# A change to a kernel

A Trainium2 kernel in Tile. Each change is traced through the code before it is run; then its result is given, and at the end why.

## The inputs

From the reference program:

~~~python
D_MODEL = 1024
BATCH = 1
SEQ = 2048
DEPTH = 1
CONV_CH = D_MODEL // 4
CONV_GROUPS = 4
CONV_WIDTH = 31
RET_VDIM = 64
RET_KDIM = RET_VDIM // 2
RET_HEADS = (3 * D_MODEL // 8) // RET_VDIM
RET_CHUNK = 128
ATT_HDIM = 64
ATT_HEADS = (3 * D_MODEL // 8) // ATT_HDIM
DILATED_BRANCHES = ((128, 1), (512, 4), (2048, 16))
ATT_BLOCK = 128
N_BUCKETS = 32
MAX_DISTANCE = 2048
D_FF = 4 * D_MODEL
EPS = 1e-6
ROPE_BASE = 10000.0
NEG_INF = -1e30
RET_W = RET_HEADS * RET_VDIM
ATT_W = ATT_HEADS * ATT_HDIM
MIX_W = CONV_CH + RET_W + ATT_W
IN_SIZES = (2 * CONV_CH, RET_HEADS * RET_KDIM, RET_HEADS * RET_KDIM, RET_W, RET_W, ATT_W, ATT_W, ATT_W)
IN_W = sum(IN_SIZES)
IN_SPLITS = [sum(IN_SIZES[:i + 1]) for i in range(len(IN_SIZES) - 1)]
kernel_name = "hybrid_conv_retention_dilated_attn"
F32 = jnp.float32
_drawn_inputs = setup_inputs
def setup_inputs(seed: int = 0) -> dict:
    key = jax.random.key(seed)
    ks = jax.random.split(key, 15)
    nrm = lambda k, shape: jax.random.normal(k, shape, F32)
    return {
        "x": nrm(ks[0], (BATCH, SEQ, D_MODEL)),
        "norm1_g": 1.0 + 0.02 * nrm(ks[1], (DEPTH, D_MODEL)),
        "w_in": nrm(ks[2], (DEPTH, D_MODEL, IN_W)) * D_MODEL ** -0.5,
        "conv_w": nrm(ks[3], (DEPTH, CONV_WIDTH, CONV_CH)) * CONV_WIDTH ** -0.5,
        "conv_b": 0.02 * nrm(ks[4], (DEPTH, CONV_CH)),
        "conv_g": 1.0 + 0.02 * nrm(ks[5], (DEPTH, CONV_CH)),
        "ret_g": 1.0 + 0.02 * nrm(ks[6], (DEPTH, RET_W)),
        "q_g": 1.0 + 0.02 * nrm(ks[7], (DEPTH, ATT_HDIM)),
        "k_g": 1.0 + 0.02 * nrm(ks[8], (DEPTH, ATT_HDIM)),
        "w_out": nrm(ks[9], (DEPTH, MIX_W, D_MODEL)) * MIX_W ** -0.5,
        "norm2_g": 1.0 + 0.02 * nrm(ks[10], (DEPTH, D_MODEL)),
        "w_ff1": nrm(ks[11], (DEPTH, D_MODEL, D_FF)) * D_MODEL ** -0.5,
        "w_ff2": nrm(ks[12], (DEPTH, D_FF, D_MODEL)) * D_FF ** -0.5,
        "rel_bias": 0.1 * nrm(ks[13], (N_BUCKETS, ATT_HEADS)),
    }
def setup_inputs(seed=0):
    import zlib
    import numpy as np
    out = dict(_drawn_inputs(seed))
    spreads = {}
    factors = {'norm1_g': 3.174,
     'conv_b': 19.315,
     'conv_g': 60.84,
     'ret_g': 7.328,
     'q_g': 8.0,
     'k_g': 8.0,
     'norm2_g': 10.65,
     'rel_bias': 23.417}
    for name, (base, spread) in spreads.items():
        noise = np.random.default_rng([zlib.crc32(name.encode()), seed]).standard_normal(out[name].shape)
        drawn = base * np.exp(spread * noise) if base else spread * noise
        out[name] = __import__('jax').numpy.asarray(drawn.astype(out[name].dtype))
    for name, factor in factors.items():
        out[name] = (out[name] * factor).astype(out[name].dtype)
    return out
~~~

## The kernel

This version passes the check below. Parts that the changes do not touch are left out, as marked.

~~~python
import math
from contextlib import ExitStack
import numpy as np
import concourse.bass as bass
from concourse import mybir
from concourse._compat import with_exitstack
F32 = mybir.dt.float32
F32R = mybir.dt.float32r
I32 = mybir.dt.int32
AF = mybir.ActivationFunctionType
ALU = mybir.AluOpType
AX = mybir.AxisListType
PSUM = bass.MemoryType.PSUM
DRAM = bass.MemoryType.DRAM
P = 128
D = 1024
KT = D // P
S = 2048
NT = S // P
FF = 4096
NF = FF // P
CONV = 256
TAPS = 31
HEADS = 6
W3 = 384
EPS = 1e-6
DILS = (1, 4, 16)
BIG = 1e30
TW = 384
HALF = 1024
GRP = 2
CH = 512
@with_exitstack
def kernel_body(ctx, tc, x, xT, w_in, g1, g2, conv_w, conv_b, conv_g, ret_g, qk_g,
                             w_out, w_ff1, w_ff2, rel_bias, ident_c, bands_c, rope_c, decay_c,
                             causal_c, groups_c, outT):
    nc = tc.nc
    const = ctx.enter_context(tc.tile_pool(name="const", bufs=1))
    small = ctx.enter_context(tc.tile_pool(name="small", bufs=4))
    dram = ctx.enter_context(tc.tile_pool(name="dram", bufs=1, space=DRAM))
    qkT_d = [dram.tile([P, 2, S], F32, name=f"qkT_d{p}") for p in range(3)]
    v_d = dram.tile([S, W3], F32, name="v_d")
    o_d = [[dram.tile([S, 132], F32, name=f"o_d{b}_{p}") for p in range(3)] for b in range(3)]
    mix_d = [[dram.tile([P, HALF], F32, name=f"mix_d{k}_{h}") for h in range(2)] for k in range(KT)]
    band_d = dram.tile([HEADS * 3, P * TW], F32, name="band_d")
    def load_const(src, shape, name):
        t = const.tile(shape, F32, name=name)
        nc.sync.dma_start(out=t[:], in_=src)
        return t
    ident = load_const(ident_c, [P, P], "ident")
    ones = const.tile([P, 1], F32, name="ones")
    nc.vector.memset(ones[:], 1.0)
    g1t = load_const(g1, [P, KT], "g1t")
    rstd = const.tile([P, NT], F32, name="rstd")
    rhalf = const.tile([P, NT], F32, name="rhalf")
    def rsqrt(y, x, n):
        b = small.tile([P, n], I32, tag=f"nb{n}", name="nb")
        t = small.tile([P, n], F32, tag=f"nt{n}", name="nt")
        nc.vector.tensor_scalar(out=b[:], in0=x.bitcast(I32), scalar1=1, scalar2=None,
                                op0=ALU.logical_shift_right)
        nc.vector.tensor_scalar(out=y.bitcast(I32), in0=b[:], scalar1=-1, scalar2=0x5F3759DF,
                                op0=ALU.mult, op1=ALU.add)
        for _ in range(3):
            nc.vector.tensor_tensor(out=t[:], in0=y, in1=x, op=ALU.mult)
            nc.vector.scalar_tensor_tensor(out=t[:], in0=t[:], scalar=-0.5, in1=y,
                                           op0=ALU.mult, op1=ALU.mult)
            nc.vector.scalar_tensor_tensor(out=y, in0=t[:], scalar=1.5, in1=y,
                                           op0=ALU.add, op1=ALU.mult)
    def bc(ap, shape, axis):
        return ap.unsqueeze(axis).to_broadcast(shape)
    psA = ctx.enter_context(tc.tile_pool(name="psA", bufs=2, space=PSUM))
    mixers = ExitStack()
    consA = mixers.enter_context(tc.tile_pool(name="consA", bufs=1))
    hp = mixers.enter_context(tc.tile_pool(name="hp", bufs=6))
    xp = mixers.enter_context(tc.tile_pool(name="xp", bufs=2))
    wp = mixers.enter_context(tc.tile_pool(name="wp", bufs=48))
    wsp = mixers.enter_context(tc.tile_pool(name="wsp", bufs=6))
    def load_a(src, shape, name):
        t = consA.tile(shape, F32, name=name)
        nc.sync.dma_start(out=t[:], in_=src)
        return t
    def split_weights(c0, n, pool, tag, stage):
        hi, lo = [], []
        for k in range(KT):
            a = pool.tile([P, n], F32R, tag=tag, name=f"whi{c0}_{k}")
            b = pool.tile([P, n], F32R, tag=tag, name=f"wlo{c0}_{k}")
            raw = stage.tile([P, n], F32, tag="raw" + tag, name=f"wraw{c0}_{k}")
            nc.sync.dma_start(out=raw[:], in_=w_in[k * P:(k + 1) * P, c0:c0 + n])
            nc.scalar.activation(out=a[:], in_=raw[:], func=AF.Copy, scale=g1t[:, k:k + 1])
            nc.vector.scalar_tensor_tensor(out=b[:], in0=raw[:], scalar=g1t[:, k:k + 1],
                                           in1=a[:].bitcast(F32), op0=ALU.mult, op1=ALU.subtract)
            hi.append(a)
            lo.append(b)
        return hi, lo
    xsrc = xT.rearrange("(k p) t -> p k t", p=P)
    def load_x(i):
        xs = xp.tile([P, KT, P], F32, tag="xs", name="xs")
        nc.sync.dma_start(out=xs[:], in_=xsrc[:, :, P * i:P * (i + 1)])
        return xs
    def load_xn(i):
        xn = cvp.tile([P, D], F32, tag="xn", name="xn")
        nc.sync.dma_start(out=xn[:], in_=x[i * P:(i + 1) * P, :])
        return xn
    def split_x(xs):
        hh = hp.tile([P, KT, P], F32R, tag="h", name="hh")
        hl = hp.tile([P, KT, P], F32R, tag="h", name="hl")
        nc.scalar.activation(out=hh[:], in_=xs[:], func=AF.Copy)
        nc.vector.tensor_tensor(out=hl[:], in0=xs[:], in1=hh[:].bitcast(F32), op=ALU.subtract)
        return hh, hl
    def gemm(ps, hs, ws):
        hh, hl = hs
        wh, wl = ws
        for k in range(KT):
            for m, (a, b) in enumerate(((hh, wh), (hh, wl), (hl, wh))):
                nc.tensor.matmul(ps, a[:, k, :], b[k][:], start=(k == 0 and m == 0), stop=(k == KT - 1 and m == 2))
    first = ExitStack()
    cvw = first.enter_context(tc.tile_pool(name="cvw", bufs=16))
    cvs = first.enter_context(tc.tile_pool(name="cvs", bufs=4))
    qkp = first.enter_context(tc.tile_pool(name="qkp", bufs=2))
    conv = ExitStack()
    cvp = conv.enter_context(tc.tile_pool(name="cvp", bufs=2, side="right"))
    cv1 = conv.enter_context(tc.tile_pool(name="cv1", bufs=1, side="right"))
    def bias_bands():
        rb = cv1.tile([33, HEADS], F32, name="rb")
        nc.vector.memset(rb[:], 1.0)
        nc.sync.dma_start(out=rb[0:32, :], in_=rel_bias)
        for b in range(3):
            bands = qkp.tile([33, TW], F32, tag="raw", name="bands", bufs=4)
            nc.sync.dma_start(out=bands[:], in_=bands_c[:, b, :])
            for h in range(HEADS):
                pb = psA.tile([P, 512], F32, tag="pt", name="pb")
                nc.tensor.matmul(pb[:, :TW], rb[:, h:h + 1].to_broadcast([33, P]), bands[:],
                                 start=True, stop=True)
                bt = qkp.tile([P, TW], F32, tag="raw", name="bt", bufs=4)
                nc.scalar.activation(out=bt[:], in_=pb[:, :TW], func=AF.Copy)
                nc.sync.dma_start(out=band_d[h * 3 + b].rearrange("(q w) -> q w", w=TW), in_=bt[:])
    x_first = [load_x(0)]
    w_conv = split_weights(0, 2 * CONV, cvw, "cw", cvs)
    xn_first = [load_xn(0)]
    x_first.append(load_x(1))
    xn_first.append(load_xn(1))
    w_att = [split_weights(1664 + g * W3, W3, wp, "w", wsp) for g in range(3)]
    bias_bands()
    cwt = cv1.tile([P, 2, TAPS], F32, name="cwt")
    nc.sync.dma_start(out=cwt[:], in_=conv_w)
    cbt = cv1.tile([P, 2], F32, name="cbt")
    nc.sync.dma_start(out=cbt[:], in_=conv_b)
    cgh = cv1.tile([P, 2], F32, name="cgh")
    nc.sync.dma_start(out=cgh[:], in_=conv_g)
    nc.vector.tensor_scalar(out=cgh[:], in0=cgh[:], scalar1=0.5, scalar2=None, op0=ALU.mult)
    grp = cv1.tile([P, 2], F32, name="grp")
    nc.sync.dma_start(out=grp[:], in_=groups_c[:, 0:2])
    cbufs = []
    gq = cv1.tile([P, 64], F32, name="gq")
    gk = cv1.tile([P, 64], F32, name="gk")
    nc.sync.dma_start(out=gk[:], in_=qk_g[1])
    nc.sync.dma_start(out=gq[:], in_=qk_g[0])
    nc.vector.scalar_tensor_tensor(out=gq[:], in0=gq[:], scalar=-0.125, in1=gk[:],
                                   op0=ALU.mult, op1=ALU.mult)
    def conv_chunk(c):
        cbuf = cbufs[c]
        accs = [cvp.tile([P, CH], F32, tag=f"acc{j}", name=f"acc{j}", bufs=1) for j in range(2)]
        for w in range(TAPS):
            for j in range(2):
                src = cbuf[:, j, w:w + CH]
                if w == 0:
                    nc.vector.tensor_scalar(out=accs[j][:], in0=src, scalar1=cwt[:, j, 0:1],
                                            scalar2=cbt[:, j:j + 1], op0=ALU.mult, op1=ALU.add)
                else:
                    nc.vector.scalar_tensor_tensor(out=accs[j][:], in0=src, scalar=cwt[:, j, w:w + 1],
                                                   in1=accs[j][:], op0=ALU.mult, op1=ALU.add)
            if w % 3 == 2:
                yield
        pm = psA.tile([P, 512], F32, tag="o", name="pm")
        for j in range(2):
            sq = cvp.tile([P, CH], F32, tag="sqc", name="sqc", bufs=1)
            nc.scalar.activation(out=sq[:], in_=accs[j][:], func=AF.Square)
            for q in range(4):
                nc.tensor.matmul(pm[:, (j * 4 + q) * 2:(j * 4 + q) * 2 + 2], sq[:, q * P:(q + 1) * P],
                                 grp[:], start=True, stop=True)
        ms = small.tile([P, 16], F32, tag="msc", name="msc")
        nc.vector.tensor_scalar(out=ms[:], in0=pm[:, 0:16], scalar1=EPS, scalar2=None, op0=ALU.add)
        rc = small.tile([P, 16], F32, tag="rc", name="rc")
        rsqrt(rc[:], ms[:], 16)
        yield
        for j in range(2):
            pr = psA.tile([P, 512], F32, tag="pt", name="pr")
            for q in range(4):
                for g in range(2):
                    cc = (j * 4 + q) * 2 + g
                    nc.tensor.matmul(pr[g * 64:(g + 1) * 64, q * P:(q + 1) * P],
                                     rc[:, cc:cc + 1].to_broadcast([P, 64]), ident[:],
                                     start=True, stop=True)
            hn = accs[j]
            nc.vector.scalar_tensor_tensor(out=hn[:], in0=accs[j][:], scalar=cgh[:, j:j + 1], in1=pr[:],
                                           op0=ALU.mult, op1=ALU.mult)
            th = cvp.tile([P, CH], F32, tag="thc", name="thc", bufs=1)
            nc.scalar.activation(out=th[:], in_=hn[:], func=AF.Tanh)
            nc.vector.scalar_tensor_tensor(out=th[:], in0=th[:], scalar=1.0, in1=hn[:],
                                           op0=ALU.add, op1=ALU.mult)
            nc.sync.dma_start(out=mix_d[j][c // 2][:, (c % 2) * CH:(c % 2 + 1) * CH], in_=th[:])
        yield
    def conv_part(i):
        xs = x_first[i] if i < 2 else load_x(i)
        hs = split_x(xs)
        xn = xn_first[i] if i < 2 else load_xn(i)
        ms = small.tile([P, 1], F32, tag="ms1", name="ms")
        nc.scalar.activation(out=xn[:], in_=xn[:], func=AF.Square, accum_out=ms[:])
        nc.vector.tensor_scalar(out=ms[:], in0=ms[:], scalar1=1.0 / D, scalar2=EPS, op0=ALU.mult, op1=ALU.add)
        rsqrt(rstd[:, i:i + 1], ms[:], 1)
        nc.vector.tensor_scalar(out=rhalf[:, i:i + 1], in0=rstd[:, i:i + 1], scalar1=0.5, scalar2=None,
                                op0=ALU.mult)
        ps = psA.tile([P, 512], F32, tag="mm", name="ps")
        gemm(ps[:], hs, w_conv)
        aa = cvp.tile([P, CONV], F32, tag="aa", name="aa")
        nc.scalar.activation(out=aa[:], in_=ps[:, 0:CONV], func=AF.Copy, scale=rhalf[:, i:i + 1])
        th = cvp.tile([P, CONV], F32, tag="th", name="th")
        nc.scalar.activation(out=th[:], in_=ps[:, CONV:2 * CONV], func=AF.Tanh, scale=rhalf[:, i:i + 1])
        nc.vector.scalar_tensor_tensor(out=aa[:], in0=th[:], scalar=1.0, in1=aa[:],
                                       op0=ALU.add, op1=ALU.mult)
        pt = psA.tile([P, 512], F32, tag="pt", name="ptc")
        for j in range(2):
            nc.tensor.transpose(pt[:, j * P:(j + 1) * P], aa[:, j * P:(j + 1) * P], ident[:])
        if i % 4 == 0:
            cbuf = cvp.tile([P, 2, TAPS - 1 + CH], F32, tag="cbuf", name="cbuf")
            if i == 0:
                nc.vector.memset(cbuf[:, :, 0:TAPS - 1], 0.0)
            else:
                nc.gpsimd.tensor_copy(out=cbuf[:, :, 0:TAPS - 1], in_=cbufs[-1][:, :, CH:CH + TAPS - 1])
            cbufs.append(cbuf)
        t0 = TAPS - 1 + (i % 4) * P
        nc.scalar.activation(out=cbufs[-1][:, :, t0:t0 + P],
                             in_=pt[:, 0:2 * P].rearrange("p (j t) -> p j t", j=2), func=AF.Copy)
        return hs
    def att_part(i, hs):
        qk = []
        ss = small.tile([P, 2 * HEADS], F32, tag="ssq", name="ssq")
        for s in range(2):
            ps = psA.tile([P, 512], F32, tag="mm", name="ps")
            gemm(ps[:, :W3], hs, w_att[s])
            raw = qkp.tile([P, W3], F32, tag="raw", name="raw", bufs=4)
            nc.scalar.activation(out=raw[:], in_=ps[:, :W3], func=AF.Copy, scale=rstd[:, i:i + 1])
            sq = qkp.tile([P, W3], F32, tag="sqq", name="sqq")
            nc.scalar.activation(out=sq[:], in_=raw[:], func=AF.Square)
            nc.vector.tensor_reduce(out=ss[:, s * HEADS:(s + 1) * HEADS],
                                    in_=sq[:].rearrange("p (h d) -> p h d", h=HEADS), axis=AX.X, op=ALU.add)
            qk.append(raw)
            yield
        ps = psA.tile([P, 512], F32, tag="mm", name="ps")
        gemm(ps[:, :W3], hs, w_att[2])
        vt = qkp.tile([P, W3], F32, tag="vt", name="vt")
        nc.scalar.activation(out=vt[:], in_=ps[:, :W3], func=AF.Copy, scale=rstd[:, i:i + 1])
        nc.sync.dma_start(out=v_d[i * P:(i + 1) * P, :], in_=vt[:])
        ms = small.tile([P, 12], F32, tag="ms12", name="ms12")
        nc.vector.tensor_scalar(out=ms[:], in0=ss[:], scalar1=1.0 / 64, scalar2=EPS,
                                op0=ALU.mult, op1=ALU.add)
        rq = small.tile([P, 12], F32, tag="rq", name="rq")
        rsqrt(rq[:], ms[:], 12)
        for s in range(2):
            v3 = qk[s][:].rearrange("p (h d) -> p h d", h=HEADS)
            nc.vector.tensor_tensor(out=v3, in0=v3, in1=bc(rq[:, s * HEADS:(s + 1) * HEADS], [P, HEADS, 64], 2),
                                    op=ALU.mult)
            if s == 0:
                nc.vector.tensor_tensor(out=v3, in0=v3, in1=bc(gq[:], [P, HEADS, 64], 1), op=ALU.mult)
            pt = psA.tile([P, 512], F32, tag="pt", name="ptq")
            for p in range(3):
                nc.tensor.transpose(pt[:, p * P:(p + 1) * P], qk[s][:, p * P:(p + 1) * P], ident[:])
            tt = qkp.tile([P, 3, P], F32, tag="tt", name="tt")
            nc.scalar.activation(out=tt[:], in_=pt[:, :W3].rearrange("p (a t) -> p a t", a=3), func=AF.Copy)
            for p in range(3):
                nc.sync.dma_start(out=qkT_d[p][:, s, i * P:(i + 1) * P], in_=tt[:, p, :])
        yield
    conv_work = []
    def some_conv(n):
        while n and conv_work:
            if next(conv_work[0], "end") == "end":
                conv_work.pop(0)
            else:
                n -= 1
    LEAD = 1
    hq = {}
    for i in range(NT + LEAD):
        if i < NT:
            hq[i] = conv_part(i)
        if i >= LEAD:
            for _ in att_part(i - LEAD, hq.pop(i - LEAD)):
                some_conv(1)
        if i % 4 == 3:
            conv_work.append(conv_chunk(i // 4))
    w_ret = [split_weights(512 + g * W3, W3, wp, "w", wsp) for g in range(3)]
    first.close()
    ret = ExitStack()
    rp = ret.enter_context(tc.tile_pool(name="rp", bufs=2, reuse_waits="tile"))
    decay = load_a(decay_c, [P, 4, HEADS], "decay")
    causal = load_a(causal_c, [P, P], "causal")
    blocks4 = load_a(groups_c[:, 2:6], [P, 4], "blocks4")
    retg = load_a(ret_g, [P, W3], "retg")
    st8 = consA.tile([P, 2, 64], F32, name="st8")
    nc.vector.memset(st8[:], 0.0)
    def retain(i):
        hs = split_x(load_x(i))
        rs = rstd[:, i:i + 1]
        rt = rp.tile([P, 2, 2, 32], F32, tag="rt", name="rt")
        nc.sync.dma_start(out=rt[:], in_=rope_c[i * P:(i + 1) * P])
        ps = psA.tile([P, 512], F32, tag="mm", name="ps")
        gemm(ps[:, :W3], hs, w_ret[0])
        raw = rp.tile([P, W3], F32, tag="raw", name="rraw", bufs=1)
        nc.scalar.activation(out=raw[:], in_=ps[:, :W3], func=AF.Copy, scale=rs)
        qk = rp.tile([P, W3], F32, tag="rqk", name="rqk")
        tmp = rp.tile([P, W3], F32, tag="rtmp", name="rtmp")
        r4 = raw[:].rearrange("p (s h d) -> p s h d", s=2, h=HEADS)
        q4 = qk[:].rearrange("p (s h d) -> p s h d", s=2, h=HEADS)
        t4 = tmp[:].rearrange("p (s h d) -> p s h d", s=2, h=HEADS)
        nc.vector.tensor_tensor(out=q4, in0=r4, in1=bc(rt[:, 0], [P, 2, HEADS, 32], 2), op=ALU.mult)
        for s in range(2):
            for e in range(2):
                nc.vector.tensor_tensor(out=t4[:, s, :, e::2], in0=r4[:, s, :, 1 - e::2],
                                        in1=bc(rt[:, 1, s, e::2], [P, HEADS, 16], 1), op=ALU.mult)
        nc.vector.tensor_tensor(out=qk[:], in0=qk[:], in1=tmp[:], op=ALU.add)
        yield
        ps = psA.tile([P, 512], F32, tag="mm", name="ps")
        gemm(ps[:, :W3], hs, w_ret[1])
        vv = rp.tile([P, W3], F32, tag="rv", name="rv")
# ... lines 324 to 327 left out
        ps = psA.tile([P, 512], F32, tag="mm", name="ps")
        gemm(ps[:, :W3], hs, w_ret[2])
        sg = rp.tile([P, W3], F32, tag="rg", name="rg")
        th = rp.tile([P, W3], F32, tag="rtmp", name="rth")
        nc.scalar.activation(out=sg[:], in_=ps[:, :W3], func=AF.Copy, scale=rhalf[:, i:i + 1])
        nc.scalar.activation(out=th[:], in_=ps[:, :W3], func=AF.Tanh, scale=rhalf[:, i:i + 1])
        nc.vector.scalar_tensor_tensor(out=sg[:], in0=th[:], scalar=1.0, in1=sg[:], op0=ALU.add, op1=ALU.mult)
        nc.gpsimd.tensor_tensor(out=sg[:], in0=sg[:], in1=retg[:], op=ALU.mult)
        yield
        pt = psA.tile([P, 512], F32, tag="pt", name="ptr")
        for s in range(2):
            nc.tensor.transpose(pt[:, s * P:(s + 1) * P], qk[:, s * 192:s * 192 + P], ident[:])
            nc.tensor.transpose(pt[0:64, (2 + s) * P:(3 + s) * P], qk[:, s * 192 + P:s * 192 + 192], ident[:])
        kT = rp.tile([P, 2, P], F32, tag="rkT", name="rkT")
        nc.scalar.activation(out=kT[:, 0, :], in_=pt[:, P:2 * P], func=AF.Copy)
        nc.scalar.activation(out=kT[0:64, 1, :], in_=pt[0:64, 3 * P:4 * P], func=AF.Copy)
        qm = rp.tile([P, HEADS, P], F32, tag="rqm", name="rqm", bufs=1)
# ... lines 345 to 348 left out
        sm = rp.tile([P, HEADS, P], F32, tag="rsm", name="rsm", bufs=1)
        for a, (h0, h1, n) in enumerate(((0, 4, P), (4, 6, 64))):
            sp = psA.tile([P, 512], F32, tag="s", name="rsp")
            w = (h1 - h0) * P
            nc.tensor.matmul(sp[:, :w], kT[0:n, a, :], qm[0:n, h0:h1, :], start=True, stop=True)
            nc.vector.tensor_tensor(out=sm[:, h0:h1, :], in0=sp[:, :w].rearrange("p (a t) -> p a t", t=P),
                                    in1=bc(causal[:], [P, h1 - h0, P], 1), op=ALU.mult)
        yield
        po = psA.tile([P, 512], F32, tag="o", name="rpo")
        for h in range(HEADS):
            a = h // 4
            n = 64 if a else P
            nc.tensor.matmul(po[:, h * 64:(h + 1) * 64], sm[:, h, :], vv[:, h * 64:(h + 1) * 64],
                             start=True, stop=(i == 0))
            if i > 0:
                nc.tensor.matmul(po[:, h * 64:(h + 1) * 64], qm[0:n, h, :], st8[0:n, a, :], start=False, stop=True)
        if i < NT - 1:
            pk = psA.tile([P, 512], F32, tag="o", name="rpk")
            for h in range(HEADS):
                r = slice(32 * (h % 4), 32 * (h % 4) + 32)
                a = h // 4
                nc.tensor.matmul(pk[r, a * 64:(a + 1) * 64], qk[:, 192 + 32 * h:192 + 32 * h + 32],
                                 vv[:, h * 64:(h + 1) * 64], start=True, stop=True)
            for a in range(2):
                n = P if a == 0 else 64
                nc.vector.tensor_tensor(out=st8[0:n, a, :], in0=st8[0:n, a, :], in1=pk[0:n, a * 64:(a + 1) * 64],
                                        op=ALU.add)
                nc.vector.tensor_scalar(out=st8[0:n, a, :], in0=st8[0:n, a, :], scalar1=decay[0:n, 3, a:a + 1],
                                        scalar2=None, op0=ALU.mult)
        sq = rp.tile([P, W3], F32, tag="rtmp", name="rsq")
        nc.scalar.activation(out=sq[:], in_=po[:, :W3], func=AF.Square)
        ss = small.tile([P, HEADS], F32, tag="rss", name="rss")
        nc.vector.tensor_reduce(out=ss[:], in_=sq[:].rearrange("p (h d) -> p h d", h=HEADS), axis=AX.X, op=ALU.add)
        nc.vector.tensor_tensor(out=ss[:], in0=ss[:], in1=decay[:, 2], op=ALU.mult)
        nc.vector.tensor_scalar(out=ss[:], in0=ss[:], scalar1=EPS, scalar2=None, op0=ALU.add)
        rr = small.tile([P, HEADS], F32, tag="rrr", name="rrr")
        rsqrt(rr[:], ss[:], HEADS)
        nc.vector.tensor_tensor(out=rr[:], in0=rr[:], in1=decay[:, 1], op=ALU.mult)
        ro = rp.tile([P, W3], F32, tag="ro", name="ro", bufs=1)
        nc.vector.tensor_tensor(out=ro[:].rearrange("p (h d) -> p h d", h=HEADS),
                                in0=po[:, :W3].rearrange("p (h d) -> p h d", h=HEADS),
                                in1=bc(rr[:], [P, HEADS, 64], 2), op=ALU.mult)
        nc.gpsimd.tensor_tensor(out=ro[:], in0=ro[:], in1=sg[:], op=ALU.mult)
        pt = psA.tile([P, 512], F32, tag="pt", name="ptr2")
        for p in range(3):
            nc.tensor.transpose(pt[:, p * P:(p + 1) * P], ro[:, p * P:(p + 1) * P], ident[:])
        rm = rp.tile([P, 3, P], F32, tag="rm", name="rm")
        nc.scalar.activation(out=rm[:], in_=pt[:, :W3].rearrange("p (a t) -> p a t", a=3), func=AF.Copy)
        t0 = (i % 8) * P
        for p in range(3):
            nc.sync.dma_start(out=mix_d[2 + p][i // 8][:, t0:t0 + P], in_=rm[:, p, :])
        yield
    for i in range(2):
        for _ in retain(i):
            some_conv(2)
    some_conv(100)
    conv.close()
    att = ExitStack()
    lp = att.enter_context(tc.tile_pool(name="lp", bufs=3, side="right", reuse_waits="tile"))
    op = att.enter_context(tc.tile_pool(name="op", bufs=3, side="right", reuse_waits="tile"))
    cp = att.enter_context(tc.tile_pool(name="cp", bufs=2, side="right", reuse_waits="tile"))
    qp = att.enter_context(tc.tile_pool(name="qp", bufs=6, side="right", reuse_waits="tile"))
    vp = att.enter_context(tc.tile_pool(name="vp", bufs=4, side="right", reuse_waits="tile"))
    evac = [0]
    def attend(big, tab, blocks, odst):
        orow = op.tile([P, 2, 132], F32, tag="orow", name="orow")
        pts = [psA.tile([P, 512], F32, tag="pt", name="pt") for _ in blocks]
        w = tab.shape[2]
        for h in range(2):
            r = slice(64 * h, 64 * h + 64)
            sp = psA.tile([P, 512], F32, tag="s", name="sp")
            for u, (qsl, ksl, vlist) in enumerate(blocks):
                n = len(vlist) * P
                nc.tensor.matmul(sp[:, u * 256:u * 256 + n], big[0][r, qsl], big[1][r, ksl], start=True, stop=True)
            for u, (qsl, ksl, vlist) in enumerate(blocks):
                nk = len(vlist)
                n = nk * P
                lt = lp.tile([P, 256], F32, tag="lt", name="lt", bufs=8)
                nc.vector.tensor_tensor_reduce(out=lt[:, :n], in0=sp[:, u * 256:u * 256 + n], in1=tab[:, h, w - n:w],
                                               scale=1.0, scalar=3.0e38, op0=ALU.add, op1=ALU.min,
                                               accum_out=orow[:, u, 128 + h:129 + h])
                nc.scalar.activation(out=lt[:, :n], in_=lt[:, :n], func=AF.Exp, scale=-1.0,
                                     bias=orow[:, u, 128 + h:129 + h], accum_out=orow[:, u, 130 + h:131 + h])
                for c in range(nk):
                    nc.tensor.transpose(pts[u][:, (h * nk + c) * P:(h * nk + c + 1) * P], lt[:, c * P:(c + 1) * P],
                                        ident[:])
        po = psA.tile([P, 512], F32, tag="o", name="po")
        for u, (qsl, ksl, vlist) in enumerate(blocks):
            nk = len(vlist)
            st = lp.tile([P, 512], F32, tag="st", name="st")
            n = 2 * nk * P
# ... lines 440 to 444 left out
            for h in range(2):
                for c in range(nk):
                    nc.tensor.matmul(po[:, u * P + h * 64:u * P + (h + 1) * 64],
                                     st[:, (h * nk + c) * P:(h * nk + c + 1) * P],
                                     vlist[c][:, h * 64:(h + 1) * 64], start=(c == 0), stop=(c == nk - 1))
        nc.scalar.activation(out=orow[:, :, 0:P], in_=po[:, 0:2 * P].rearrange("p (u c) -> p u c", u=2), func=AF.Copy)
        nc.sync.dma_start(out=odst, in_=orow[:])
    def band_table(p, b, full):
        w = 2 * P if full else P
        t = cp.tile([P, 2, w], F32, tag="tab", name="tab", bufs=3)
        for h in range(2):
            src = band_d[(2 * p + h) * 3 + b][127:127 + P * (TW - 1)].rearrange("(q w) -> q w", w=TW - 1)
            nc.sync.dma_start(out=t[:, h, :], in_=src[:, 2 * P - w:2 * P])
        return t
    def attention_all():
        late = []
        def later():
            if late and late[0][0] <= 0:
                combine(*late.pop(0)[1:])
                return True
            for x in late:
                x[0] -= 1
            return False
        for p in range(3):
            pc = slice(p * P, (p + 1) * P)
            big = []
            for s in range(2):
                t = qp.tile([P, S], F32, tag=f"qk{s}", name=f"qkt{s}", bufs=1)
                nc.sync.dma_start(out=t[:], in_=qkT_d[p][:, s, :])
                big.append(t)
            tab16 = band_table(p, 2, False)
            tab4 = band_table(p, 1, True)
# ... lines 477 to 483 left out
            for r0 in range(0, 16, 2):
                if r0 % 4 == 0:
                    vt = vp.tile([P, 4, P], F32, tag="v", name="v16")
                    nc.sync.dma_start(out=vt[:], in_=v16[:, r0:r0 + 4, :])
                blocks = []
                for r in (r0, r0 + 1):
                    sl = slice(r, r + 16 * P - 15, 16)
                    blocks.append((sl, sl, [vt[:, r % 4, :]]))
                attend(big, tab16, blocks, o16[:, r0:r0 + 2, :])
                yield
                if later():
                    yield
            for half in range(2):
                for r in range(4):
                    m0 = 2 * half
                    lo0 = max(m0 - 1, 0)
                    vt = vp.tile([P, 4, P], F32, tag="v", name="v4")
                    nc.sync.dma_start(out=vt[:, :m0 + 2 - lo0, :], in_=v4[r][:, lo0:m0 + 2, :])
                    blocks = []
                    for m in (m0, m0 + 1):
                        lo = max(m - 1, 0)
                        q0 = 512 * m + r
                        blocks.append((slice(q0, q0 + 4 * P - 3, 4), slice(512 * lo + r, q0 + 4 * P - 3, 4),
                                       [vt[:, mm - lo0, :] for mm in range(lo, m + 1)]))
                    attend(big, tab4, blocks, o4[r][:, m0:m0 + 2, :])
                    yield
                    if later():
                        yield
                prev = None
                for n in range(8 * half, 8 * half + 8, 2):
                    n0 = max(n - 1, 0)
                    vt = vp.tile([P, 4, P], F32, tag="v", name="v1")
                    nc.sync.dma_start(out=vt[:, :n + 2 - n0, :], in_=v1[:, n0:n + 2, :])
                    blocks = []
                    for nn in (n, n + 1):
                        lo = max(nn - 1, 0)
                        blocks.append((slice(nn * P, (nn + 1) * P), slice(lo * P, (nn + 1) * P),
                                       [vt[:, m - n0, :] for m in range(lo, nn + 1)]))
                    attend(big, tab1, blocks, o1[:, n:n + 2, :])
                    if n % 4 == 2:
                        late.append([2, p, n // 4])
                    yield
                    if later():
# ... lines 527 to 531 left out
    def combine(p, g):
        pt = psA.tile([P, 512], F32, tag="pt", name="ptm")
        for u in range(2):
            ot = cp.tile([P, 2, 3, 132], F32, tag="ot", name="ot")
            t0 = g * 512 + u * 256
            for b in range(3):
                nc.sync.dma_start(out=ot[:, :, b, :],
                                  in_=o_d[b][p][t0:t0 + 256, :].rearrange("(n k) c -> k n c", k=P))
            nm = ot[:, :, :, 128:130]
            sv = ot[:, :, :, 130:132]
            mn = small.tile([P, 2, 2], F32, tag="mn", name="mn")
            nc.vector.tensor_tensor(out=mn[:], in0=nm[:, :, 0, :], in1=nm[:, :, 1, :], op=ALU.min)
            nc.vector.tensor_tensor(out=mn[:], in0=mn[:], in1=nm[:, :, 2, :], op=ALU.min)
            e = small.tile([P, 2, 3, 2], F32, tag="e", name="e")
# ... lines 546 to 548 left out
            se = small.tile([P, 2, 3, 2], F32, tag="se", name="se")
            for n in range(2):
                nc.vector.tensor_tensor(out=se[:, n], in0=e[:, n], in1=sv[:, n], op=ALU.mult)
            den = small.tile([P, 2, 2], F32, tag="den", name="den")
            nc.vector.tensor_tensor(out=den[:], in0=se[:, :, 0, :], in1=se[:, :, 1, :], op=ALU.add)
            nc.vector.tensor_tensor(out=den[:], in0=den[:], in1=se[:, :, 2, :], op=ALU.add)
            nc.vector.reciprocal(out=den[:], in_=den[:])
            for b in range(3):
                nc.vector.tensor_tensor(out=e[:, :, b, :], in0=e[:, :, b, :], in1=den[:], op=ALU.mult)
            mt = cp.tile([P, 2, P], F32, tag="mt", name="mt")
            for n in range(2):
                ov = ot[:, n, :, 0:P].rearrange("p b (h d) -> p b h d", h=2)
                nc.vector.tensor_tensor(out=ov, in0=ov, in1=bc(e[:, n], [P, 3, 2, 64], 3), op=ALU.mult)
                nc.gpsimd.tensor_tensor(out=mt[:, n, :], in0=ot[:, n, 0, 0:P], in1=ot[:, n, 1, 0:P], op=ALU.add)
                nc.gpsimd.tensor_tensor(out=mt[:, n, :], in0=mt[:, n, :], in1=ot[:, n, 2, 0:P], op=ALU.add)
                nc.tensor.transpose(pt[:, (u * 2 + n) * P:(u * 2 + n + 1) * P], mt[:, n, :], ident[:])
        mo = cp.tile([P, 512], F32, tag="mo", name="mo", bufs=1)
        nc.scalar.activation(out=mo[:], in_=pt[:], func=AF.Copy)
# ... lines 567 to 570 left out
        for _ in retain(i):
# ... lines 572 to 575 left out
    for _ in heads:
# ... lines 577 to 580 left out
    constC = ctx.enter_context(tc.tile_pool(name="constC", bufs=1, reuse_waits="tile"))
    ap_ = ctx.enter_context(tc.tile_pool(name="actp", bufs=17, reuse_waits="tile"))
    stp = ctx.enter_context(tc.tile_pool(name="stp", bufs=3, reuse_waits="tile"))
    wcp = ctx.enter_context(tc.tile_pool(name="wcp", bufs=10, reuse_waits="tile"))
    x1p = ctx.enter_context(tc.tile_pool(name="x1p", bufs=8, reuse_waits="tile"))
    tp = ctx.enter_context(tc.tile_pool(name="tp", bufs=2, reuse_waits="tile"))
    hidp = ctx.enter_context(tc.tile_pool(name="hidp", bufs=8, reuse_waits="tile"))
    turn = [0]
    def bank(name):
        turn[0] += 1
        return psA.tile([P, CH], F32, tag=("mm", "s", "pt", "o")[turn[0] % 4], name=name)
    g2t = constC.tile([P, KT], F32, name="g2t")
    nc.sync.dma_start(out=g2t[:], in_=g2)
    def split(src, pool, tag, shape):
        a = pool.tile(shape, F32R, tag=tag, name="hi_" + tag)
        b = pool.tile(shape, F32R, tag=tag, name="lo_" + tag)
        raw = stp.tile(shape, F32, tag="stage", name="stage")
        nc.sync.dma_start(out=raw[:], in_=src)
        nc.scalar.activation(out=a[:], in_=raw[:], func=AF.Copy)
        nc.vector.tensor_tensor(out=b[:], in0=raw[:], in1=a[:].bitcast(F32), op=ALU.subtract)
        return a, b
    def mm3(ps, w, wsel, act, csel, first, last):
        for m, (a, b) in enumerate(((0, 0), (0, 1), (1, 0))):
            nc.tensor.matmul(ps, w[a][wsel], act[b][csel], start=(first and m == 0), stop=(last and m == 2))
    for H in range(2):
        mix = [split(mix_d[k][H][:], ap_, "act", [P, HALF]) for k in range(KT)]
        x1 = []
        ssum = [tp.tile([P, CH], F32, tag="ssum", name=f"ssum{c}") for c in range(2)]
        for d in range(KT):
            wo = split(w_out[d], wcp, "w", [P, KT, P])
            xt = x1p.tile([P, HALF], F32, tag="x1", name=f"x1_{d}")
            nc.sync.dma_start(out=xt[:], in_=xT[d * P:(d + 1) * P, H * HALF:(H + 1) * HALF])
            for c in range(2):
# ... lines 614 to 620 left out
                else:
                    sq = tp.tile([P, CH], F32, tag="sq", name="sq2")
# ... lines 623 to 625 left out
        h2 = [(ap_.tile([P, HALF], F32R, tag="act", name=f"h2h{k}"), ap_.tile([P, HALF], F32R, tag="act", name=f"h2l{k}"))
              for k in range(KT)]
        for c in range(2):
# ... lines 629 to 632 left out
            ms = small.tile([P, 4], F32, tag="ms4", name="ms4")
            nc.vector.tensor_scalar(out=ms[:], in0=pm[:, 0:4], scalar1=1.0 / D, scalar2=EPS,
                                    op0=ALU.mult, op1=ALU.add)
            r2 = small.tile([P, 4], F32, tag="r2", name="r2")
# ... lines 637 to 641 left out
            for k in range(KT):
                hf = tp.tile([P, CH], F32, tag="r", name="hf")
# ... lines 644 to 648 left out
        def ff1(g):
            hid, w2 = [], []
            for f in range(g * GRP, (g + 1) * GRP):
                w1 = split(w_ff1[f], wcp, "w", [P, KT, P])
                hh = hidp.tile([P, HALF], F32R, tag="hid", name="hidh")
                hl = hidp.tile([P, HALF], F32R, tag="hid", name="hidl")
                for c in range(2):
# ... lines 656 to 659 left out
                    r = tp.tile([P, CH], F32, tag="r", name="r")
# ... lines 661 to 667 left out
        def ff2(g, hid, w2):
            for d in range(KT):
                for c in range(2):
                    cs = slice(c * CH, (c + 1) * CH)
                    ps = bank("pso")
                    for u in range(GRP):
                        mm3(ps[:], w2[u], (slice(None), slice(d * P, (d + 1) * P)), hid[u], (slice(None), cs),
                            u == 0, u == GRP - 1)
                    nc.vector.tensor_tensor(out=x1[d][:, cs], in0=x1[d][:, cs], in1=ps[:], op=ALU.add)
                if g == NF // GRP - 1:
                    nc.sync.dma_start(out=outT[d * P:(d + 1) * P, H * HALF:(H + 1) * HALF], in_=x1[d][:])
# ... lines 679 to 739 left out
def kernel(**inputs):
# ... lines 741 to 745 left out
    args = [nc.dram_tensor(n, v.shape, mybir.dt.from_np(v.dtype), kind="ExternalInput").ap()
            for n, v in arrays.items()]
    out = nc.dram_tensor("outT", (D, S), F32, kind="ExternalOutput").ap()
# ... lines 749 to 753 left out
~~~

## The check

Each version is built for the chip and then run in the instruction-level simulator with its race detector on. The run must end, and the outputs must be finite and agree with the reference within bounds. A version can fail by a data race, a semaphore race, a deadlock, NaN or inf, wrong values, a read of memory that it has not written, or a refusal by the build. The simulator fills memory that was never written with NaN and refuses most reads of bytes that still belong to an earlier tile. Tile gives a tile its slot at its first write; tiles of one tag take their slots in the order in which the code first writes them, while other ready work may be reordered; a deadlock over slots is found when the kernel is built. The race detector takes semaphore waits and drains, with what follows from them, as order. Queue order serves between TensorE's matmuls and transposes, except in the row-tile case below; on another engine it does not order a compute instruction's write after an earlier compute instruction's read, whatever the distance. It also counts as data races, when nothing orders them, two engines on one PSUM bank and 32-partition quadrant, reads included; two matmuls from different row tiles of one tiling mode into one bank and quadrant; and two Pool instructions in which different Q7 cores both read or both write the same 16 partitions, the cores being counted from each operand's start partition. A wait on an engine's compute instruction covers its earlier compute instructions. Most reads of SBUF or PSUM bytes last written under another tensor's name are refused, padding included.

## Change 1, to the kernel above

~~~diff
--- before.py
+++ after.py
@@ -29,6 +29,7 @@
 TW = 384
 HALF = 1024
 GRP = 2
+CHUNKS = {0: 4, 4: 4, 8: 4, 12: 2, 14: 2}
 CH = 512
 @with_exitstack
 def kernel_body(ctx, tc, x, xT, w_in, g1, g2, conv_w, conv_b, conv_g, ret_g, qk_g,
@@ -71,10 +72,7 @@
     psA = ctx.enter_context(tc.tile_pool(name="psA", bufs=2, space=PSUM))
     mixers = ExitStack()
     consA = mixers.enter_context(tc.tile_pool(name="consA", bufs=1))
-    hp = mixers.enter_context(tc.tile_pool(name="hp", bufs=6))
-    xp = mixers.enter_context(tc.tile_pool(name="xp", bufs=2))
     wp = mixers.enter_context(tc.tile_pool(name="wp", bufs=48))
-    wsp = mixers.enter_context(tc.tile_pool(name="wsp", bufs=6))
     def load_a(src, shape, name):
         t = consA.tile(shape, F32, name=name)
         nc.sync.dma_start(out=t[:], in_=src)
@@ -84,7 +82,7 @@
         for k in range(KT):
             a = pool.tile([P, n], F32R, tag=tag, name=f"whi{c0}_{k}")
             b = pool.tile([P, n], F32R, tag=tag, name=f"wlo{c0}_{k}")
-            raw = stage.tile([P, n], F32, tag="raw" + tag, name=f"wraw{c0}_{k}")
+            raw = stage.tile([P, n], F32, tag="raw", name=f"wraw{c0}_{k}")
             nc.sync.dma_start(out=raw[:], in_=w_in[k * P:(k + 1) * P, c0:c0 + n])
             nc.scalar.activation(out=a[:], in_=raw[:], func=AF.Copy, scale=g1t[:, k:k + 1])
             nc.vector.scalar_tensor_tensor(out=b[:], in0=raw[:], scalar=g1t[:, k:k + 1],
@@ -94,7 +92,7 @@
         return hi, lo
     xsrc = xT.rearrange("(k p) t -> p k t", p=P)
     def load_x(i):
-        xs = xp.tile([P, KT, P], F32, tag="xs", name="xs")
+        xs = hx["x"].tile([P, KT, P], F32, tag="xs", name="xs")
         nc.sync.dma_start(out=xs[:], in_=xsrc[:, :, P * i:P * (i + 1)])
         return xs
     def load_xn(i):
@@ -102,8 +100,8 @@
         nc.sync.dma_start(out=xn[:], in_=x[i * P:(i + 1) * P, :])
         return xn
     def split_x(xs):
-        hh = hp.tile([P, KT, P], F32R, tag="h", name="hh")
-        hl = hp.tile([P, KT, P], F32R, tag="h", name="hl")
+        hh = hx["h"].tile([P, KT, P], F32R, tag="h", name="hh")
+        hl = hx["h"].tile([P, KT, P], F32R, tag="h", name="hl")
         nc.scalar.activation(out=hh[:], in_=xs[:], func=AF.Copy)
         nc.vector.tensor_tensor(out=hl[:], in0=xs[:], in1=hh[:].bitcast(F32), op=ALU.subtract)
         return hh, hl
@@ -114,8 +112,10 @@
             for m, (a, b) in enumerate(((hh, wh), (hh, wl), (hl, wh))):
                 nc.tensor.matmul(ps, a[:, k, :], b[k][:], start=(k == 0 and m == 0), stop=(k == KT - 1 and m == 2))
     first = ExitStack()
+    wsp = first.enter_context(tc.tile_pool(name="wsp", bufs=6))
+    hx = {"h": first.enter_context(tc.tile_pool(name="hp", bufs=8)),
+          "x": first.enter_context(tc.tile_pool(name="xp", bufs=2))}
     cvw = first.enter_context(tc.tile_pool(name="cvw", bufs=16))
-    cvs = first.enter_context(tc.tile_pool(name="cvs", bufs=4))
     qkp = first.enter_context(tc.tile_pool(name="qkp", bufs=2))
     conv = ExitStack()
     cvp = conv.enter_context(tc.tile_pool(name="cvp", bufs=2, side="right"))
@@ -135,7 +135,7 @@
                 nc.scalar.activation(out=bt[:], in_=pb[:, :TW], func=AF.Copy)
                 nc.sync.dma_start(out=band_d[h * 3 + b].rearrange("(q w) -> q w", w=TW), in_=bt[:])
     x_first = [load_x(0)]
-    w_conv = split_weights(0, 2 * CONV, cvw, "cw", cvs)
+    w_conv = split_weights(0, 2 * CONV, cvw, "cw", wsp)
     xn_first = [load_xn(0)]
     x_first.append(load_x(1))
     xn_first.append(load_xn(1))
@@ -158,24 +158,25 @@
     nc.vector.scalar_tensor_tensor(out=gq[:], in0=gq[:], scalar=-0.125, in1=gk[:],
                                    op0=ALU.mult, op1=ALU.mult)
     def conv_chunk(c):
-        cbuf = cbufs[c]
-        accs = [cvp.tile([P, CH], F32, tag=f"acc{j}", name=f"acc{j}", bufs=1) for j in range(2)]
+        tile0, nt, cbuf = cbufs[c]
+        w_ = nt * P
+        accs = [cvp.tile([P, CH], F32, tag=f"acc{j}", name=f"acc{j}", bufs=1)[:, :w_] for j in range(2)]
         for w in range(TAPS):
             for j in range(2):
-                src = cbuf[:, j, w:w + CH]
+                src = cbuf[:, j, w:w + w_]
                 if w == 0:
-                    nc.vector.tensor_scalar(out=accs[j][:], in0=src, scalar1=cwt[:, j, 0:1],
+                    nc.vector.tensor_scalar(out=accs[j], in0=src, scalar1=cwt[:, j, 0:1],
                                             scalar2=cbt[:, j:j + 1], op0=ALU.mult, op1=ALU.add)
                 else:
-                    nc.vector.scalar_tensor_tensor(out=accs[j][:], in0=src, scalar=cwt[:, j, w:w + 1],
-                                                   in1=accs[j][:], op0=ALU.mult, op1=ALU.add)
+                    nc.vector.scalar_tensor_tensor(out=accs[j], in0=src, scalar=cwt[:, j, w:w + 1],
+                                                   in1=accs[j], op0=ALU.mult, op1=ALU.add)
             if w % 3 == 2:
                 yield
         pm = psA.tile([P, 512], F32, tag="o", name="pm")
         for j in range(2):
-            sq = cvp.tile([P, CH], F32, tag="sqc", name="sqc", bufs=1)
-            nc.scalar.activation(out=sq[:], in_=accs[j][:], func=AF.Square)
-            for q in range(4):
+            sq = cvp.tile([P, CH], F32, tag="tc", name="sqc", bufs=1)[:, :w_]
+            nc.scalar.activation(out=sq, in_=accs[j], func=AF.Square)
+            for q in range(nt):
                 nc.tensor.matmul(pm[:, (j * 4 + q) * 2:(j * 4 + q) * 2 + 2], sq[:, q * P:(q + 1) * P],
                                  grp[:], start=True, stop=True)
         ms = small.tile([P, 16], F32, tag="msc", name="msc")
@@ -185,20 +186,20 @@
         yield
         for j in range(2):
             pr = psA.tile([P, 512], F32, tag="pt", name="pr")
-            for q in range(4):
+            for q in range(nt):
                 for g in range(2):
                     cc = (j * 4 + q) * 2 + g
                     nc.tensor.matmul(pr[g * 64:(g + 1) * 64, q * P:(q + 1) * P],
                                      rc[:, cc:cc + 1].to_broadcast([P, 64]), ident[:],
                                      start=True, stop=True)
             hn = accs[j]
-            nc.vector.scalar_tensor_tensor(out=hn[:], in0=accs[j][:], scalar=cgh[:, j:j + 1], in1=pr[:],
+            nc.vector.scalar_tensor_tensor(out=hn, in0=accs[j], scalar=cgh[:, j:j + 1], in1=pr[:, :w_],
                                            op0=ALU.mult, op1=ALU.mult)
-            th = cvp.tile([P, CH], F32, tag="thc", name="thc", bufs=1)
-            nc.scalar.activation(out=th[:], in_=hn[:], func=AF.Tanh)
-            nc.vector.scalar_tensor_tensor(out=th[:], in0=th[:], scalar=1.0, in1=hn[:],
+            th = cvp.tile([P, CH], F32, tag="tc", name="thc", bufs=1)[:, :w_]
+            nc.scalar.activation(out=th, in_=hn, func=AF.Tanh)
+            nc.vector.scalar_tensor_tensor(out=th, in0=th, scalar=1.0, in1=hn,
                                            op0=ALU.add, op1=ALU.mult)
-            nc.sync.dma_start(out=mix_d[j][c // 2][:, (c % 2) * CH:(c % 2 + 1) * CH], in_=th[:])
+            nc.sync.dma_start(out=mix_d[j][tile0 // 8][:, (tile0 % 8) * P:(tile0 % 8) * P + w_], in_=th)
         yield
     def conv_part(i):
         xs = x_first[i] if i < 2 else load_x(i)
@@ -221,15 +222,16 @@
         pt = psA.tile([P, 512], F32, tag="pt", name="ptc")
         for j in range(2):
             nc.tensor.transpose(pt[:, j * P:(j + 1) * P], aa[:, j * P:(j + 1) * P], ident[:])
-        if i % 4 == 0:
+        if i in CHUNKS:
             cbuf = cvp.tile([P, 2, TAPS - 1 + CH], F32, tag="cbuf", name="cbuf")
             if i == 0:
                 nc.vector.memset(cbuf[:, :, 0:TAPS - 1], 0.0)
             else:
-                nc.gpsimd.tensor_copy(out=cbuf[:, :, 0:TAPS - 1], in_=cbufs[-1][:, :, CH:CH + TAPS - 1])
-            cbufs.append(cbuf)
-        t0 = TAPS - 1 + (i % 4) * P
-        nc.scalar.activation(out=cbufs[-1][:, :, t0:t0 + P],
+                w_ = cbufs[-1][1] * P
+                nc.gpsimd.tensor_copy(out=cbuf[:, :, 0:TAPS - 1], in_=cbufs[-1][2][:, :, w_:w_ + TAPS - 1])
+            cbufs.append((i, CHUNKS[i], cbuf))
+        t0 = TAPS - 1 + (i - cbufs[-1][0]) * P
+        nc.scalar.activation(out=cbufs[-1][2][:, :, t0:t0 + P],
                              in_=pt[:, 0:2 * P].rearrange("p (j t) -> p j t", j=2), func=AF.Copy)
         return hs
     def att_part(i, hs):
@@ -277,7 +279,7 @@
                 conv_work.pop(0)
             else:
                 n -= 1
-    LEAD = 1
+    LEAD = 2
     hq = {}
     for i in range(NT + LEAD):
         if i < NT:
@@ -285,11 +287,13 @@
         if i >= LEAD:
             for _ in att_part(i - LEAD, hq.pop(i - LEAD)):
                 some_conv(1)
-        if i % 4 == 3:
-            conv_work.append(conv_chunk(i // 4))
+        if i < NT and i == cbufs[-1][0] + cbufs[-1][1] - 1:
+            conv_work.append(conv_chunk(len(cbufs) - 1))
     w_ret = [split_weights(512 + g * W3, W3, wp, "w", wsp) for g in range(3)]
     first.close()
     ret = ExitStack()
+    hx["h"] = ret.enter_context(tc.tile_pool(name="hp2", bufs=6, reuse_waits="tile"))
+    hx["x"] = ret.enter_context(tc.tile_pool(name="xp2", bufs=2, reuse_waits="tile"))
     rp = ret.enter_context(tc.tile_pool(name="rp", bufs=2, reuse_waits="tile"))
     decay = load_a(decay_c, [P, 4, HEADS], "decay")
     causal = load_a(causal_c, [P, P], "causal")
@@ -400,7 +404,7 @@
         yield
     for i in range(2):
         for _ in retain(i):
-            some_conv(2)
+            some_conv(1)
     some_conv(100)
     conv.close()
     att = ExitStack()
~~~

### Trace

1. The diff, hunk by hunk.
 - `CHUNKS = {0: 4, 4: 4, 8: 4, 12: 2, 14: 2}` gives the conv chunks a start tile and a tile count.
 - `hp`, `xp` and `wsp` leave `mixers`.
 - `split_weights` stages under tag "raw".
 - `load_x` and `split_x` take their pools from `hx`.
 - `first` gains `wsp` (6), `hp` (8) and `xp` (2), and loses `cvs`. `w_conv` stages in `wsp`.
 - `conv_chunk` uses width `w_ = nt * P`, loops `q` over `nt`, shares tag "tc" between `sqc` and `thc`, and stores at `tile0`.
 - `conv_part` opens a `cbuf` at the `CHUNKS` keys and stores triples.
 - `LEAD` becomes 2, and the append condition changes.
 - `hp2` and `xp2` open in `ret`. `some_conv(2)` becomes `some_conv(1)`.

2. Space in the first phase, bytes per partition, tiles padded to 32.
 - Left side: `wp` 48·1536 = 73728, `wsp` 6·2048 = 12288, `hp` 8·4096 = 32768, `xp` 8192, `cvw` 32768, `qkp` 6144+3072+3072+3072 = 15360. Sum 175104.
 - Right side, `cvp`: xn 8192, acc0 and acc1 4096, tc 2048, aa 2048, th 2048, cbuf 2·4352 = 8704 at most. Sum 27136. `cv1` is about 900.
 - `const` is about 704, `small` about 4480 over the printed tags, `consA` 96+512+32+1536+512 = 2688.
 - Total about 211012, against about 208 KiB, the usable figure in the Trainium skill's SBUF page. The printed tags fit with about 1.8 KiB left.
 - Growth over the passing code: +3072 (`wsp`), +8192 (`hp`), −8192 (`cvs`), −2048 (tag merge) = +1024. Some tags in `small` may be in left-out lines, so a small doubt about space stays.

3. Staging under one tag. The "raw" slots in `wsp` serve [128, 512] tiles first and [128, 384] tiles later, and a slot is sized to the largest. Each raw tile is loaded over exactly the width that is read. `w_ret` is split before `first.close()`, so `wsp` is still open. This closes.

4. `hx` lookup. `load_x(0)` is called after `hx` is assigned, and `retain` runs after `hx["h"]` and `hx["x"]` are rebound. The closures read the dictionary at call time. With `LEAD = 2`, three tiles of `h` live together, 6 of 8 slots. In `retain` at most a few pairs are live against 6 slots, as before.

5. `cbuf` slots, two under the tag. `att_part` yields three times per tile, so three conv steps run per trip. A chunk has 10 tap yields (w = 2, 5, ..., 29) plus two, so 12.
 - Chunk 0 is appended after i = 3 and runs in i = 4..7. The third cbuf comes at i = 8.
 - Chunk 1 runs in i = 8..11. The fourth cbuf comes at i = 12.
 - Chunk 2 runs from i = 12 and has six yields by the end of i = 13, through w = 17. At i = 14 the fifth cbuf needs the slot of chunk 2's cbuf, whose taps 18..30 come later in the code.
 Can this be a cycle? The fifth cbuf's first write waits for those taps. The taps need only `accs`, already in their slots, `cwt`, and the old cbuf, all written. They need no PSUM slot and nothing from tile 14. `ptc` of tile 14 holds a "pt" slot meanwhile, but the taps do not need one. Ready work may be reordered ahead, so no cycle appears from the printed lines.

6. History copies. At i = 12, `w_ = 512`, and columns 512:542 of the previous cbuf are read; its tiles filled 30..541. At i = 14, `w_ = 256`, and 256:286 are read; tiles 12 and 13 filled 30..285. Written in both cases. `t0` at i = 13 is 30+128 = 158, and at i = 15 the same. Pool touches SBUF only.

7. Append condition: i = 3, 7, 11, 13, 15 append chunks 0..4. For i = 16, 17 the `i < NT` term stops it. Stores: chunk 3 goes to `mix_d[j][1]` columns 512:768, chunk 4 to 768:1024. The halves are covered.

8. Tag "tc", one slot. First writes in code order: sq for j = 0, sq for j = 1, th for j = 0, th for j = 1. Each earlier tile's readers (the `pm` matmuls, or the store) do not depend on a later one. No cycle. `accs[j]` is written and read only over `w_`, and `pr[:, :w_]` is filled by q in 0..nt−1 and both g. This closes.

9. The `pm` bank, chunk by chunk. The matmuls write `pm[:, (j * 4 + q) * 2:(j * 4 + q) * 2 + 2]` with `for q in range(nt)`.
 - nt = 4: j = 0 gives columns 0..7, j = 1 gives 8..15. All 16 are written.
 - nt = 2: j = 0 gives columns 0..3, j = 1 gives 8..11. Columns 4..7 and 12..15 get no write.
 Is the next read narrowed? The line falls between two hunks and is unchanged: `nc.vector.tensor_scalar(out=ms[:], in0=pm[:, 0:16], scalar1=EPS, ...)`. It reads all 16 columns.

10. What those columns hold in chunk 3. `pm` is a fresh tile of tag "o", bufs 2. Its slot was used earlier: by `pm` of chunks 0..2, and perhaps by `rpo` (columns 0..383) or `rpk` (0..127) of `retain`. Chunk 3 takes six yields in i = 16, 17, so its `pm` step falls in `retain` or later. In each case columns 4..7 carry bytes of an earlier tile. A matmul with `start=True` does not fill them: the Trainium skill's PSUM page says the first matmul clears bits over the bank and that unwritten bytes keep their old data. So the read meets another tile's bytes.

11. Does it matter that the results are unused? `pr` uses `rc` only at `cc` for q < 2, so the values would not reach the output. The check still refuses the read itself. Chunk 4 repeats it.

12. `hp2` and `xp2` open over space that `first` freed; their tiles are fully written by the DMA, or by `split_x`, before any read. `some_conv(100)` exceeds the remaining yields, so all chunks end before `conv.close()`.

13. Weighing: the space and the slot order at i = 14 leave a small doubt at build time. The read of `pm[:, 0:16]` with eight of its columns unwritten happens on every schedule, first in chunk 3. The forecast is a refused read of another tile's PSUM bytes.

Verdict before the run: it reads memory that it has not written, or goes out of bounds (chance of passing: 4 in 100).

### Result

The version read memory that it had not written, or went out of bounds.

~~~text
RuntimeError: Attempt to read data for psum tensor pm_4172 (id: 149) accessed memory that's potentially conflicting with
  - rpk_4126 (line 370, id: 147)
~~~

## Trying a fix

Steps 9 and 10 found this. The refused tile is `pm_4172`, the half-length chunk's `pm`; the conflicting bytes are `rpk_4126`'s, from line 370. The repair must match written to read columns. Packing by `nt` does so without computing on filler.

~~~diff
--- before.py
+++ after.py
@@ -178,10 +178,10 @@
             nc.scalar.activation(out=sq, in_=accs[j], func=AF.Square)
             for q in range(nt):
-                nc.tensor.matmul(pm[:, (j * 4 + q) * 2:(j * 4 + q) * 2 + 2], sq[:, q * P:(q + 1) * P],
+                nc.tensor.matmul(pm[:, (j * nt + q) * 2:(j * nt + q) * 2 + 2], sq[:, q * P:(q + 1) * P],
                                  grp[:], start=True, stop=True)
-        ms = small.tile([P, 16], F32, tag="msc", name="msc")
-        nc.vector.tensor_scalar(out=ms[:], in0=pm[:, 0:16], scalar1=EPS, scalar2=None, op0=ALU.add)
-        rc = small.tile([P, 16], F32, tag="rc", name="rc")
-        rsqrt(rc[:], ms[:], 16)
+        ms = small.tile([P, 4 * nt], F32, tag="msc", name="msc")
+        nc.vector.tensor_scalar(out=ms[:], in0=pm[:, 0:4 * nt], scalar1=EPS, scalar2=None, op0=ALU.add)
+        rc = small.tile([P, 4 * nt], F32, tag="rc", name="rc")
+        rsqrt(rc[:], ms[:], 4 * nt)
         yield
         for j in range(2):
@@ -189,5 +189,5 @@
             for q in range(nt):
                 for g in range(2):
-                    cc = (j * 4 + q) * 2 + g
+                    cc = (j * nt + q) * 2 + g
                     nc.tensor.matmul(pr[g * 64:(g + 1) * 64, q * P:(q + 1) * P],
                                      rc[:, cc:cc + 1].to_broadcast([P, 64]), ident[:],
~~~

For `nt` = 2 the matmuls fill columns 0 to 7 and the read takes 0:8; for `nt` = 4 nothing changes. `cc` follows the same packing, up to 7. `rsqrt` with n = 8 adds tags `nb8` and `nt8` to `small`: 2·4·32 = 256 bytes per partition, leaving about 1.5 KiB by the trace's count. The remaining risks are left-out tags and a fault later in the run, hidden by this one. Both look small. Chance of passing: 88 in 100.

The patched version passed the check.

The pass confirms that the packed columns are the ones read, and that `nb8` and `nt8` fit in this build; their 256 bytes follow from the code. The patched version was not run on a chip. Columns 4 to 7 are now written before they are read, and columns 12 to 15 are no longer read in a half-length chunk, so the fault is cured, without added order. Both half-length chunks and the rest of the change stay, and the printed lines show no further place to mend.

## Why change 1 failed

The rule, from the check, is that most reads of bytes still belonging to an earlier tile are refused, this one included, whether or not the result is used later. Before the change, `range(4)` for both values of `j` filled all 16 columns that `in0=pm[:, 0:16]` reads.

On a chip (not run) only the checker's objection remains by the code: `rsqrt` works element by element, and `pr` takes only the `cc` columns that were written.

The trace in hindsight. The forecast was right. Step 9 decided it; step 10 named the earlier owner among its candidates, and step 11 saw that the stale results go unused. Step 2's total counted only the printed `small` tags, and more may sit in left-out lines, as the step says. The failing version reached simulation, so the build's space doubt and step 5's slot-cycle doubt at i = 14 are settled for that build, and the patched version's pass settles them with its two added tags. Where chunk 3's `pm` step falls inside `retain` depends partly on a left-out stretch. The pass shows no second fault behind the first.

To carry over. When a loop that fills a PSUM tile gets a variable trip count, compare the columns it now writes with every later read of that tile, including unchanged lines between the hunks.
